# A change to a kernel

A Trainium2 kernel in raw Bass. Each change is traced through the code before it is run; then its result is given, and at the end why.

## The inputs

From the reference program:

~~~python
D_MODEL = 1024
BATCH = 1
SEQ = 512
DEPTH = 1
SB_HEADS = 16
SB_HEAD_DIM = 64
SB_WIDTH = SB_HEADS * SB_HEAD_DIM
RET_HEADS = 4
RET_QK_DIM = 256
RET_V_DIM = 2 * RET_QK_DIM
RET_QK_WIDTH = RET_HEADS * RET_QK_DIM
RET_V_WIDTH = RET_HEADS * RET_V_DIM
N_BRANCH = 2
BLOCK = 128
D_FF = -(-8 * D_MODEL // (3 * 256)) * 256
ROPE_BASE = 10000.0
EPS = 1e-6
N_MOD = 6
IN_SPLITS = (SB_WIDTH, 2 * SB_WIDTH, 3 * SB_WIDTH,
             3 * SB_WIDTH + RET_QK_WIDTH,
             3 * SB_WIDTH + 2 * RET_QK_WIDTH,
             3 * SB_WIDTH + 2 * RET_QK_WIDTH + RET_V_WIDTH,
             3 * SB_WIDTH + 2 * RET_QK_WIDTH + 2 * RET_V_WIDTH)
IN_WIDTH = 3 * SB_WIDTH + 2 * RET_QK_WIDTH + 2 * RET_V_WIDTH + N_BRANCH * D_MODEL
CHUNK = 64
D_MIX = D_MODEL
A_HEADS = 8
A_HEAD_DIM = 64
A_WIDTH = A_HEADS * A_HEAD_DIM
IDX_HEADS = 8
IDX_DIM = 32
TOPK_MAX = 256
B_HEADS = 4
B_KEY_DIM = 64
B_VAL_DIM = 128
B_WIDTH = B_HEADS * B_VAL_DIM
B_KEY_WIDTH = B_HEADS * B_KEY_DIM
def setup_inputs(seed=0):
    out = dict(first_inputs(seed))
    for name, value in second_inputs(seed + 1).items():
        if name != "x":
            out[name + "_2"] = value
    return out
def setup_inputs(seed=0):
    import zlib
    import numpy as np
    out = dict(_drawn_inputs(seed))
    spreads = {}
    factors = {'g_norm1': 2.819,
     'b_branch': 8.0,
     'g_norm2': 2.822,
     'b_gate_2': 8.0,
     'gla_norm_2': 6.794,
     'rel_bias_2': 3.732,
     'norm_ffn_2': 3.945,
     'norm_final_2': 2.834}
    for name, (base, spread) in spreads.items():
        noise = np.random.default_rng([zlib.crc32(name.encode()), seed]).standard_normal(out[name].shape)
        drawn = base * np.exp(spread * noise) if base else spread * noise
        out[name] = jnp.asarray(drawn.astype(out[name].dtype))
    for name, factor in factors.items():
        out[name] = (out[name] * factor).astype(out[name].dtype)
    return out
~~~

## The kernel

This version passes the check below. Parts that the changes do not touch are left out, as marked.

~~~python
import math
from contextlib import ExitStack
import numpy as np
import concourse.bass as bass
from concourse import mybir
F32 = mybir.dt.float32
F32R = mybir.dt.float32r
ALU = mybir.AluOpType
ACTF = mybir.ActivationFunctionType
AX = mybir.AxisListType
P = 128
S = 512
D = 1024
KT = D // P
# ... lines 15 to 22 left out
NROWS = 118
# ... lines 24 to 52 left out
class Queue:
    def __init__(self, name):
        self.name, self.ops, self.n, self.seen = name, [], 0, {}
    def put(self, fn, *after, count=True):
        need = {}
        for sem, value in flat(after):
            if self.seen.get(sem, 0) < value:
                need[sem] = max(need.get(sem, 0), value)
        self.seen.update(need)
        self.n += count
        self.ops.append((need, fn, self.name if count else None, 1))
        return (self.name, self.n) if count else None
    def last(self):
# ... lines 66 to 78 left out
        self.items, self.users, self.at, self.busy = items, [[] for _ in items], 0, [False] * len(items)
    def free(self):
        return not all(self.busy)
    def take(self):
        while all(self.busy):
            Ring.more()
        while self.busy[self.at % len(self.items)]:
            self.at += 1
        i = self.at % len(self.items)
        self.at += 1
        self.busy[i] = True
        return i, self.items[i], self.users[i]
    def give(self, i, *tokens):
        assert self.busy[i]
        self.busy[i] = False
        self.users[i] = list(tokens)
def program(nc, a, out, scratch):
    pe, dve, act, pool, sp = (Queue(n) for n in ("pe", "dve", "act", "pool", "sp"))
    dma_count = {}
    def dma(q, sem, fn, *after):
        need = {}
        for s_, v in flat(after):
            if q.seen.get(s_, 0) < v:
                need[s_] = max(need.get(s_, 0), v)
        q.seen.update(need)
        dma_count[sem] = dma_count.get(sem, 0) + 16
        q.ops.append((need, fn, sem, 16))
        return (sem, dma_count[sem])
    def fence():
        return [q.last() for q in (pe, dve, act, pool)]
    base = ExitStack()
    def sb(name, shape, dt=F32, ctx=base):
        return ctx.enter_context(nc.sbuf_tensor(name, shape, dt))
    V, A_, G, T_ = nc.vector, nc.scalar, nc.gpsimd, nc.tensor
    with base:
        bank = [base.enter_context(nc.psum_tensor(f"bank{i}", [P, S], F32)) for i in range(8)]
        GB, ZB, CB, OB = Ring(bank[0:3]), Ring(bank[3:5]), Ring(bank[5:7]), Ring(bank[7:8])
        STG = Ring([sb(f"stg{i}", [P, 2048]) for i in range(3)])
        WH = [sb(f"wh{i}", [P, 1024], F32R) for i in range(3)]
        WL = [sb(f"wl{i}", [P, 1024], F32R) for i in range(3)]
        WU = Ring(list(zip(WH, WL)))
        TMP = Ring([sb(f"tmp{i}", [P, S]) for i in range(8)])
        ident = sb("ident", [P, P])
        matf = sb("matf", [P, 4, P])
        matr = sb("matr", [P, 3, P], F32R)
        col = sb("col", [P, NROWS])
        mod = sb("mod", [P, 48])
        small = sb("small", [P, 320])
        XR = sb("XR", [P, KT, S])
        hH = sb("hH", [P, KT, S], F32R)
        hL = sb("hL", [P, KT, S], F32R)
        SQ = sb("SQ", [P, S])
        scol = [0]
        def cell(n):
# ... lines 133 to 143 stand in the diff
        z, zb, u = ZB.take()
        t = pe.put(lambda: T_.transpose(zb[:, 0:NROWS], rows[0:NROWS, 0:P], ident[0:NROWS, 0:NROWS]), t_rows, t_mats)
        t_col = dve.put(lambda: V.tensor_copy(col[:, :], zb[:, 0:NROWS]), t)
        ZB.give(z, t_col)
        TMP.give(i_rows, t)
        def C(name, k):
            j = ROWS[name][0] + k
            return col[:, j:j + 1]
        pair = sb("pair", [P, KT, 2])
        t_pair = dve.put(lambda: V.memset(pair[:, :, 0:1], 1.0))
        t_pair = [t_pair, dve.put(lambda: V.tensor_tensor(pair[:, :, 1], col[:, 88:96], col[:, 88:96], ALU.mult), t_col)]
        cact = cell(8)
        t_cact = act.put(lambda: A_.activation(cact, col[:, 0:8], ACTF.Silu), t_col)
        e6 = cell(1)
        t_eps = dve.put(lambda: V.memset(e6, EPS))
        blocks, jobs = [], []
        def wblock(src, kn, cols):
            blocks.append({"src": src, "kn": kn, "cols": cols, "loaded": False})
            return len(blocks) - 1
        def wcols(w, c0, cols=256, k0=0, kn=8):
            v = w[0] if len(w.shape) == 3 else w
            v = v.rearrange("(k p) c -> p k c", p=P)
            return wblock([(0, v[:, k0:k0 + kn, c0:c0 + cols])], kn, cols)
        def load(b):
            if b >= len(blocks) or blocks[b]["loaded"]:
                return
            blk = blocks[b]
            blk["loaded"] = True
            i, st, users = STG.take()
            view = st[:, 0:blk["kn"] * blk["cols"]].rearrange("p (k c) -> p k c", k=blk["kn"])
            toks = []
            for c0, src in blk["src"]:
                n = src.shape[2]
                toks.append(dma(sp, f"d_w{i}_{len(toks)}", lambda c0=c0, n=n, src=src: nc.sync.dma_start(view[:, :, c0:c0 + n], src), users))
            blk.update(slot=i, view=view, tok=toks, uses=[])
        def done_with(b, tok, last):
            blocks[b]["uses"].append(tok)
            if last:
                STG.give(blocks[b]["slot"], *blocks[b]["uses"])
        leng = [pool]
        def job(b, half, fn, by="c", last=None, raw=False):
            jobs.append({"b": b, "half": half, "fn": fn, "by": by, "raw": raw, "last": (half == 1) if last is None else last, "leng": leng[0]})
        def prep(j):
            b = j["b"]
            load(b)
            for n in (b + 1, b + 2):
                if n < len(blocks) and not blocks[n]["loaded"] and STG.free():
                    load(n)
            if j["raw"]:
                j["raw"](j)
                return
            blk = blocks[b]
            i, (wh, wl), users = WU.take()
            kn, cols = blk["kn"], blk["cols"]
            if j["by"] == "c":
                w = cols // 2 if cols > 128 else cols
                src = blk["view"][:, :, j["half"] * w:(j["half"] + 1) * w]
                kk, ww = kn, w
            else:
                kk, ww = min(2, kn - 2 * j["half"]), cols
                src = blk["view"][:, 2 * j["half"]:2 * j["half"] + kk, :]
            h = wh[:, 0:kk * ww].rearrange("p (k c) -> p k c", k=kk)
            lo = wl[:, 0:kk * ww].rearrange("p (k c) -> p k c", k=kk)
            th = act.put(lambda: A_.activation(h, src, ACTF.Copy), blk["tok"], users)
            if j["leng"] is pool:
                tl = pool.put(lambda: G.tensor_tensor(lo, src, h, ALU.subtract), th, users)
            else:
                tl = dve.put(lambda: V.tensor_tensor(lo, src, h, ALU.subtract), th, users)
            done_with(b, tl, j["last"])
            j.update(slot=i, h=h, l=lo, tok=[th, tl])
        def gemm(ps, w, xs, first, last, w0=0, x0=0, n=None, c0=0, after=()):
            tok = None
            for k in range(n):
                wh, wl = w["h"][:, w0 + k, c0:c0 + P], w["l"][:, w0 + k, c0:c0 + P]
                xh, xl = xs["h"](x0 + k), xs["l"](x0 + k)
                dep = [w["tok"], xs["tok"][x0 + k], after]
                pe.put(lambda wh=wh, xh=xh, k=k: T_.matmul(ps, wh, xh, start=(first and k == 0), stop=False), dep, count=False)
                pe.put(lambda wh=wh, xl=xl: T_.matmul(ps, wh, xl, start=False, stop=False), count=False)
                end = k == n - 1
                tok = pe.put(lambda wl=wl, xh=xh, st=(last and k == n - 1): T_.matmul(ps, wl, xh, start=False, stop=st), count=end)
                slot()
            return tok
        def acts(H, L, n):
            return {"h": lambda k: H[:, k, :], "l": lambda k: L[:, k, :], "H": H, "L": L, "tok": [None] * n}
        def split(src, x, k, tok, eh=act, el=dve, free=()):
            H, L = x["h"](k), x["l"](k)
            if eh is act:
                th = act.put(lambda: A_.activation(H, src, ACTF.Copy), tok, free)
            else:
                th = dve.put(lambda: V.tensor_copy(H, src), tok, free)
            if el is dve:
                tl = dve.put(lambda: V.tensor_tensor(L, src, H, ALU.subtract), tok, th, free)
            else:
                tl = pool.put(lambda: G.tensor_tensor(L, src, H, ALU.subtract), tok, th, free)
            x["tok"][k] = [th, tl]
            return tl
        fore = []
        def more():
            if later:
                flush()
# ... lines 244 to 255 left out
        rate = [0.0, 0.0]
        side = []
        def slot():
            if side and next(side[0], True):
                side.pop(0)
            rate[1] += rate[0]
            while rate[1] >= 1:
                rate[1] -= 1
                advance()
        later = []
        def due():
            for x in list(later):
                if x[0] <= 0:
                    later.remove(x)
                    x[1]()
                else:
                    x[0] -= 1
        def flush():
            while later:
                later.pop(0)[1]()
        def need(key):
            while key not in hold:
                more()
            return hold[key]
        def finish():
            flush()
            n = 0
# ... lines 283 to 289 stand in the diff
            return todo, steps
        plan = []
        def stage(steps=0):
            for j in jobs:
                plan.append(("job", j, steps))
            jobs.clear()
        def do(fn):
            plan.append(("do", fn, 0))
        h = acts(hH, hL, KT)
        hold = {}
        def ada_steps(j):
            blk = blocks[j["b"]]
# ... lines 302 to 314 stand in the diff
                for _ in j["steps"]:
                    pass
# ... lines 317 to 364 stand in the diff
        masks = sb("masks", [P, 3, S], ctx=phs)
        def load_masks():
            hold["mask"] = dma(pool, "d_mask", lambda: G.dma_start(masks[:, :, :], a["k_masks"][:, :, :]), fence())
        do(load_masks)
        osH = sb("osH", [P, KT, S], F32R, ctx=phs)
        osL = sb("osL", [P, KT, S], F32R, ctx=phs)
        QT = Ring([sb(f"q{i}", [P, S], ctx=phs) for i in range(3)])
        KTi = Ring([sb(f"k{i}", [P, S], ctx=phs) for i in range(3)])
        VT = Ring([sb(f"v{i}", [P, S], ctx=phs) for i in range(3)])
        ZS = Ring([sb(f"zs{i}", [P, S], ctx=phs) for i in range(5)])
        SPR = Ring([(sb(f"sph{i}", [P, S], F32R, ctx=phs), sb(f"spl{i}", [P, S], F32R, ctx=phs)) for i in range(5)])
        osb = acts(osH, osL, KT)
        phs_first = [None]
        def evac_fm(ring, scale, psg, tok, eng=None, alias=()):
            i, dst, users = ring.take()
            if eng is act:
                t = act.put(lambda: A_.activation(dst[:, :], psg[:, :], ACTF.Copy, scale=scale), tok, users, alias)
            else:
                t = dve.put(lambda: V.tensor_scalar(dst[:, :], psg[:, :], scale, None, ALU.mult), tok, users, alias)
            return i, dst, t
        def to_tokens(src, dst, tok, free, eng=dve, rows_=P):
            z, zb, users = ZB.take()
            for i in range(4):
                t = pe.put(lambda i=i: T_.transpose(zb[:, i * P:i * P + rows_], src[0:rows_, i * P:(i + 1) * P], ident[0:rows_, 0:rows_]),
                           tok, users, count=(i == 3))
            zv = zb[:, :].rearrange("p (i c) -> p i c", i=4)[:, :, 0:rows_]
            if eng is dve:
                t2 = dve.put(lambda: V.tensor_copy(dst, zv), t, free)
            else:
                t2 = act.put(lambda: A_.activation(dst, zv, ACTF.Copy), t, free)
            ZB.give(z, t2)
            return t, t2
        PATS = [(2, [(0, 2, 0), (1, 2, 256)]), (1, [(0, 1, 0), (0, 3, 384)]), (1, [(1, 1, 0), (1, 3, 384)]),
                (0, [(0, 0, 0)]), (0, [(1, 0, 0)])]
        def both_tables():
            act.put(lambda: A_.preload_act_table_set("natural_log_exp_and_others"), count=False)
        def attend_pair(p, q, k):
            if p == 0:
                both_tables()
            (qi, qt, tq), (ki, kt, tk) = q, k
            zs, sps = {}, {}
            where = {}
            def softplus(n):
                zi, zt, t2, jt, tt = zs[n]
# ... lines 409 to 415 stand in the diff
                z, zb, users = ZB.take()
                t = None
                for (hh, j, off) in secs:
                    w = S - P * j
                    where[hh, j] = (n, off)
                    t = pe.put(lambda hh=hh, j=j, off=off, w=w, zb=zb: T_.matmul(
                        zb[:, off:off + w], kt[64 * hh:64 * hh + 64, j * P:(j + 1) * P], qt[64 * hh:64 * hh + 64, j * P:S],
                        start=True, stop=True), tq, tk, users, t if m == 2 else None)
                zi, zt, us = ZS.take()
                t1 = dve.put(lambda zt=zt, zb=zb, m=m: V.scalar_tensor_tensor(zt[:, :], zb[:, :], 0.125, masks[:, m, :], ALU.mult, ALU.add), t, us, hold["mask"])
                ZB.give(z, t1)
                jt, tt, us = TMP.take()
                t2 = act.put(lambda tt=tt, zt=zt: A_.activation(tt[:, :], zt[:, :], ACTF.Abs), t1, us)
                t2 = act.put(lambda tt=tt: A_.activation(tt[:, :], tt[:, :], ACTF.Exp, scale=-1.0), t2)
                t2 = act.put(lambda tt=tt: A_.activation(tt[:, :], tt[:, :], ACTF.Ln, bias=1.0), t2)
                zs[n] = (zi, zt, t2, jt, tt)
                yield
                if n > 1:
                    softplus(n - 2)
                yield
            softplus(len(PATS) - 2)
            yield
            softplus(len(PATS) - 1)
            yield
            yield
            tqk = pe.last()
            pend = []
            for n, (m, secs) in enumerate(PATS):
                c, cb, users = CB.take()
                for (hh, j, off) in secs:
                    w = S - P * j
                    ops = []
                    for jj in range(j, 4):
                        nn, o2 = where[hh, jj]
                        w2 = S - P * jj
                        for half in (1, 2):
                            ops.append((TRI if jj == j else NEG1, sps[nn][half][:, o2:o2 + w2], off + w - w2, w2, sps[nn][3]))
                    for e, (mat, mov, o3, w2, td) in enumerate(ops):
                        t = pe.put(lambda mat=mat, mov=mov, o3=o3, w2=w2, e=e, ne=len(ops), cb=cb: T_.matmul(
                            cb[:, o3:o3 + w2], mat, mov, start=(e == 0), stop=(e == ne - 1)), td, t_mr, users, count=(e == len(ops) - 1))
                zi, zt = zs[n][:2]
                t1 = dve.put(lambda zt=zt, cb=cb: V.tensor_tensor(zt[:, :], cb[:, :], zt[:, :], ALU.add), t)
                CB.give(c, t1)
# ... lines 459 to 462 left out
            for n in sps:
                SPR.give(sps[n][0], pe.last())
# ... lines 465 to 469 left out
            for hh in range(2):
                for j in range(4):
                    n, off = where[hh, j]
                    w = S - P * j
                    t = pe.put(lambda hh=hh, j=j, n=n, off=off, w=w: T_.matmul(
# ... lines 475 to 485 left out
            tl = split(tt[:, :], osb, p, t1, eh=act, el=pool)
            TMP.give(jt, tl)
            yield
        pairs = {}
        def sb_job(kind, p):
            def fn(j):
                g, gb, users = GB.take()
                t = gemm(gb[:, :], j, h, True, True, n=KT, after=users)
                WU.give(j["slot"], t)
                if kind == "q":
                    pairs[p, "q"] = evac_fm(QT, 1.0, gb, t, act)
                    GB.give(g, pairs[p, "q"][2])
                elif kind == "k":
                    pairs[p, "k"] = evac_fm(KTi, 1.0, gb, t, act)
                    GB.give(g, pairs[p, "k"][2])
                else:
                    jt, tt, us = TMP.take()
                    t1 = act.put(lambda: A_.activation(tt[:, :], gb[:, :], ACTF.Copy), t, us)
                    GB.give(g, t1)
# ... lines 505 to 509 left out
                    later.append([1, turn])
                    fore.append(attend_pair(p, pairs[p, "q"], pairs[p, "k"]))
# ... lines 512 to 514 left out
        for p2 in range(4):
            bs = [wcols(w_in, base_ + p2 * 256) for base_ in ()]
            for kind, b0 in (("q", 0), ("k", 1024), ("v", 2048)):
                b = wcols(w_in, b0 + p2 * 256)
                job(b, 0, sb_job(kind, 2 * p2))
                job(b, 1, sb_job(kind, 2 * p2 + 1))
                if ada_left:
                    f0 = ada_left.pop(0)
                    job(wcols(a["w_ada"], f0 * P), 0, ada_job(f0), last=True, raw=ada_prep)
            stage(1)
        O_RQ, O_RK, O_RV, O_RG, O_BR = 3072, 4096, 5120, 7168, 9216
        def gate_sb(f):
            def fn(j):
                g, gb, users = GB.take()
                t = gemm(gb[:, :], j, h, True, True, n=KT, after=users)
                WU.give(j["slot"], t)
                t1 = act.put(lambda: A_.activation(XR[:, f, :], gb[:, :], ACTF.Sigmoid, bias=C("b_branch", f)), t)
                GB.give(g, t1)
# ... lines 533 to 537 left out
        for f2 in range(4):
            b = wcols(w_in, O_BR + f2 * 256)
            job(b, 0, gate_sb(2 * f2))
            job(b, 1, gate_sb(2 * f2 + 1))
            if ada_left:
                f0 = ada_left.pop(0)
                job(wcols(a["w_ada"], f0 * P), 0, ada_job(f0), last=True, raw=ada_prep)
        stage(1.0)
        do(finish)
        def proj_sb(f):
            def fn(j):
                g, gb, users = GB.take()
                t = gemm(gb[:, :], j, osb, True, True, n=KT, after=users)
                WU.give(j["slot"], t)
                t1 = dve.put(lambda: V.tensor_tensor(XR[:, f, :], gb[:, :], XR[:, f, :], ALU.mult), t, xr_tok[f])
                GB.give(g, t1)
                xr_tok[f] = t1
            return fn
        for f2 in range(4):
            b = wcols(a["w_proj_sb"], f2 * 256)
            job(b, 0, proj_sb(2 * f2))
            job(b, 1, proj_sb(2 * f2 + 1))
        stage()
# ... lines 561 to 563 left out
        do(new_phase)
# ... lines 565 to 568 left out
        def load_decay():
            hold["rot"] = dma(pool, "d_rot", lambda: G.dma_start(cosr[:, :, :], a["k_rot"][:, :, :]), alias[0])
            hold["dec"] = dma(pool, "d_dec", lambda: G.dma_start(decay[:, :, :], a["k_decay"][:, :, :]), alias[0])
        do(load_decay)
        RG = Ring([sb("rg0", [P, 4, S], ctx=phr)])
        ACC = sb("ACC", [P, KT, S], ctx=phr)
# ... lines 575 to 578 left out
        RQ = Ring([sb(f"rq{i}", [P, 2, S], ctx=phv) for i in range(2)])
        RK = Ring([sb(f"rk{i}", [P, 2, S], ctx=phv) for i in range(2)])
        RV = Ring([sb(f"rv{i}", [P, 4, S], ctx=phv) for i in range(2)])
# ... lines 582 to 584 left out
        def rot_job(what, hh, half, pair_={}):
            def fn(j):
                g, gb, users = GB.take()
                t = gemm(gb[:, :], j, h, True, True, n=KT, after=users)
# ... lines 589 to 592 left out
                g0, gb0, t0 = pair_["a"]
                i, dst, us = (RQ if what == "q" else RK).take()
                parts = []
                reads0, reads1 = [], []
                for o in range(2):
                    jt, ta, u1 = TMP.take()
                    r0 = dve.put(lambda ta=ta, o=o: V.tensor_tensor(ta[:, :], gb0[:, :], cosr[:, o, :], ALU.mult), t0, hold["rot"], u1)
                    jt2, tb, u2 = TMP.take()
                    r1 = dve.put(lambda tb=tb, o=o: V.tensor_tensor(tb[:, :], gb[:, :], cosr[:, 1 - o, :], ALU.mult), t, u2)
                    tt = pool.put(lambda ta=ta, tb=tb, o=o: G.tensor_tensor(dst[:, o, :], ta[:, :], tb[:, :], ALU.subtract if o == 0 else ALU.add), r0, r1, us, alias[0])
                    TMP.give(jt, tt)
                    TMP.give(jt2, tt)
                    parts.append(tt)
                GB.give(g0, r0)
                GB.give(g, r1)
                hd[hh, what] = (i, dst, parts)
            return fn
        def rv_job(hh, d):
            def fn(j):
                g, gb, users = GB.take()
                t = gemm(gb[:, :], j, h, True, True, n=KT, after=users)
                WU.give(j["slot"], t)
                jt, tt, us = TMP.take()
                t1 = act.put(lambda: A_.activation(tt[:, :], gb[:, :], ACTF.Copy), t, us)
                GB.give(g, t1)
                if d == 0:
                    i, dst, u2 = RV.take()
                    hd[hh, "v"] = (i, dst, [], list(flat([u2, alias[0]])))
                i, dst, toks, fr = hd[hh, "v"]
                def turn():
                    t2, t3 = to_tokens(tt, dst[:, :, d * P:(d + 1) * P], t1, fr, eng=act)
                    TMP.give(jt, t2)
                    toks.append(t3)
                later.append([1, turn])
                if hh == 3 and d == 3:
                    fore.append(retain(hh))
            return fn
        def rg_job(hh, d):
            def fn(j):
                g, gb, users = GB.take()
                t = gemm(gb[:, :], j, h, True, True, n=KT, after=users)
                WU.give(j["slot"], t)
                if d == 0:
                    i, dst, u2 = RG.take()
                    hd[hh, "g"] = (i, dst, [], list(flat([u2, alias[0]])))
                i, dst, toks, fr = hd[hh, "g"]
                t1 = act.put(lambda: A_.activation(dst[:, d, :], gb[:, :], ACTF.Silu), t, fr)
                GB.give(g, t1)
                toks.append(t1)
                if d == 3 and hh < 3:
                    fore.append(retain(hh))
            return fn
        RPAT = [[(0, 0)], [(1, 0), (3, 384)], [(2, 0)]]
        def rsqrt_rows(sq, tok, n, pause=0):
            o, ob, users = OB.take()
            for i in range(4):
                t = pe.put(lambda i=i: T_.matmul(ob[:, i:i + 1], sq[:, i * P:(i + 1) * P], ONEC, start=True, stop=True), tok, users, t_mats, count=(i == 3))
# ... lines 650 to 657 left out
        def spread_steps(o, ob, sums, tok, n, extra=None, pause=0):
            act.put(lambda: A_.preload_act_table(ACTF.Sqrt), count=False)
            ci, (v, w), cu = rcell.take()
            if extra is None:
                t1 = act.put(lambda: A_.activation(v, sums, ACTF.Sqrt, bias=e6, scale=1.0 / n), tok, t_eps, cu)
            else:
                t1 = dve.put(lambda: V.scalar_tensor_tensor(w, sums, 1.0 / n, extra[0], ALU.mult, ALU.add), tok, extra[1], cu)
# ... lines 665 to 667 left out
            for i in range(4):
                t3 = dve.put(lambda i=i: V.tensor_scalar(tt[:, i * P:(i + 1) * P], ident[:, :], w[:, i:i + 1], None, ALU.mult), t2, us, t_mats)
            for _ in range(pause):
                yield
            for i in range(4):
                t4 = pe.put(lambda i=i: T_.matmul(ob[:, i * P:(i + 1) * P], ONES, tt[:, i * P:(i + 1) * P], start=True, stop=True), t3, t1, count=(i == 3))
            TMP.give(jt, t4)
            rcell.give(ci, t3)
            return o, ob, t4
# ... lines 677 to 679 left out
        def retain(hh):
# ... lines 681 to 685 left out
            for n, secs in enumerate(RPAT):
                z, zb, users = ZB.take()
                for (j, off) in secs:
                    w = S - P * j
                    for kk in range(2):
                        t = pe.put(lambda j=j, off=off, w=w, kk=kk, zb=zb: T_.matmul(
                            zb[:, off:off + w], k[:, kk, j * P:(j + 1) * P], q[:, kk, j * P:S], start=(kk == 0), stop=(kk == 1)),
                            tq, tk, users, count=(kk == 1))
                jt, tt, us = TMP.take()
                for (j, off) in secs:
                    w = S - P * j
                    t1 = dve.put(lambda tt=tt, zb=zb, off=off, w=w: V.tensor_tensor(tt[:, off:off + w], zb[:, off:off + w], decay[:, hh, 0:w], ALU.mult), t, us, hold["dec"])
                    sc[j] = (tt, off, t1)
                ZB.give(z, t1)
                held.append(jt)
# ... lines 701 to 705 left out
            for d in range(4):
                c, cb, users = CB.take()
                for j in range(4):
                    tt, off, ts = sc[j]
                    w = S - P * j
                    t = pe.put(lambda tt=tt, off=off, j=j, w=w, d=d, cb=cb: T_.matmul(
                        cb[:, j * P:S], v[:, j, d * P:(d + 1) * P], tt[:, off:off + w], start=(j == 0), stop=(j == 3)),
                        ts, tv, users, count=(j == 3))
                jt, tt, us = TMP.take()
                t1 = act.put(lambda tt=tt, cb=cb: A_.activation(tt[:, :], cb[:, :], ACTF.Square), t, us)
                t2 = dve.put(lambda d=d, cb=cb: V.tensor_tensor(g[:, d, :], cb[:, :], g[:, d, :], ALU.mult), t, tg, t1)
                CB.give(c, t1, t2)
                if d == 0:
                    t3 = dve.put(lambda tt=tt: V.tensor_copy(SQ[:, :], tt[:, :]), t1, SQU[0])
                else:
                    t3 = pool.put(lambda tt=tt: G.tensor_tensor(SQ[:, :], SQ[:, :], tt[:, :], ALU.add), t1, t3)
# ... lines 722 to 733 left out
            for d in range(4):
                t4 = dve.put(lambda d=d: V.tensor_tensor(g[:, d, :], g[:, d, :], rsb[:, :], ALU.mult), t)
                tl = split(g[:, d, :], orx, d, t4, eh=act, el=dve, free=[or_free[0], alias[0]])
                yield
            OB.give(o, t4)
            RG.give(gi, tl, orx["tok"])
            hold["or", hh] = True
        def pret_job(hh, f):
            def fn(j):
                if f == 0:
                    need(("or", hh))
                for e in range(2):
                    ff = f + e
                    g, gb, users = GB.take()
                    t = gemm(gb[:, :], j, orx, True, True, n=4, c0=e * P, after=users)
                    if hh == 0:
                        t1 = act.put(lambda ff=ff, gb=gb: A_.activation(ACC[:, ff, :], gb[:, :], ACTF.Copy), t, alias[0])
                    else:
                        t1 = dve.put(lambda ff=ff, gb=gb: V.tensor_tensor(ACC[:, ff, :], gb[:, :], ACC[:, ff, :], ALU.add), t, acc_tok[ff])
                    GB.give(g, t1)
# ... lines 754 to 759 left out
        def pret_jobs(hh):
            for c in range(2):
                b = wcols(a["w_proj_ret"], c * 512, cols=512, k0=4 * hh, kn=4)
                job(b, 0, pret_job(hh, 4 * c))
                job(b, 1, pret_job(hh, 4 * c + 2))
        def qk_jobs(hh):
            for what, o0 in (("q", O_RQ), ("k", O_RK)):
                b = wcols(w_in, o0 + hh * 256)
                job(b, 0, rot_job(what, hh, 0))
                job(b, 1, rot_job(what, hh, 1))
        def v_jobs(hh):
            for dd in range(2):
                b = wcols(w_in, O_RV + hh * 512 + dd * 256)
                job(b, 0, rv_job(hh, 2 * dd))
                job(b, 1, rv_job(hh, 2 * dd + 1))
        def g_jobs(hh):
            for dd in range(2):
                b = wcols(w_in, O_RG + hh * 512 + dd * 256)
                job(b, 0, rg_job(hh, 2 * dd))
                job(b, 1, rg_job(hh, 2 * dd + 1))
        for hh in range(3):
            qk_jobs(hh)
            v_jobs(hh)
            stage(0.55)
# ... lines 784 to 786 left out
            stage(0)
        qk_jobs(3)
        stage(0.9)
        g_jobs(3)
        v_jobs(3)
        stage(0.2)
        pret_jobs(2)
        stage(0.9)
        pret_jobs(3)
        stage(0)
        do(finish)
        phv.close()
        mH = sb("mH", [P, KT, S], F32R, ctx=phr)
        mL = sb("mL", [P, KT, S], F32R, ctx=phr)
        X2 = sb("X2", [P, 4, D], ctx=phr)
        mg = acts(mH, mL, KT)
        do(new_phase)
        do(lambda: hold.update(x=dma(act, "d_x2", lambda: A_.dma_start(X2[:, :, :], a["x"][0].rearrange("(i p) d -> p i d", p=P)), alias[0])))
        def gate_ret(f):
            def fn(j):
                g, gb, users = GB.take()
                t = gemm(gb[:, :], j, h, True, True, n=KT, after=users)
                WU.give(j["slot"], t)
                jt, tt, us = TMP.take()
                t1 = act.put(lambda: A_.activation(tt[:, :], gb[:, :], ACTF.Sigmoid, bias=C("b_branch", 8 + f)), t, us)
                GB.give(g, t1)
                t2 = dve.put(lambda: V.tensor_tensor(ACC[:, f, :], ACC[:, f, :], tt[:, :], ALU.mult), t1, acc_tok[f])
                TMP.give(jt, t2)
                t3 = dve.put(lambda: V.tensor_tensor(XR[:, f, :], ACC[:, f, :], XR[:, f, :], ALU.add), t2, xr_tok[f])
                split(XR[:, f, :], mg, f, t3, eh=act, el=dve, free=alias[0])
            return fn
        for f2 in range(4):
            b = wcols(w_in, O_BR + 1024 + f2 * 256)
            job(b, 0, gate_ret(2 * f2))
            job(b, 1, gate_ret(2 * f2 + 1))
        stage(0)
        def add_square(f, tok):
            jt, tt, us = TMP.take()
            t1 = act.put(lambda: A_.activation(tt[:, :], XR[:, f, :], ACTF.Square), tok, us)
            def sums():
                if f == 0:
                    hold["sum"] = OB.take()
                o, ob, users = hold["sum"]
                for i in range(4):
                    t = pe.put(lambda i=i: T_.matmul(ob[:, 2 * i:2 * i + 2], tt[:, i * P:(i + 1) * P], pair[:, f, :], start=(f == 0 and i == 0),
                                                     stop=(f == KT - 1 and i == 3), skip_group_check=True), t1, users, t_pair, count=(i == 3))
                TMP.give(jt, t)
                if f == KT - 1:
                    hold["sums"] = (o, ob, t)
            later.append([1, sums])
        def sums_by_token():
            flush()
            o, ob, t = hold["sums"]
            return o, ob, ob[:, 0:8].rearrange("p (i c) -> p i c", c=2), t
        def out_job(f):
            def fn(j):
                z, zb, users = ZB.take()
                for i in range(4):
                    tz = pe.put(lambda i=i: T_.transpose(zb[:, i * P:(i + 1) * P], X2[:, i, f * P:(f + 1) * P], ident[:, :]),
                                hold["x"], users, count=(i == 3))
                jt, tt, us = TMP.take()
                t2 = act.put(lambda: A_.activation(tt[:, :], zb[:, :], ACTF.Copy), tz, us)
                ZB.give(z, t2)
                g, gb, users = GB.take()
                t = gemm(gb[:, :], j, mg, True, True, n=KT, after=users)
                WU.give(j["slot"], t)
                t1 = dve.put(lambda: V.scalar_tensor_tensor(XR[:, f, :], gb[:, :], mod[:, 16 + f:17 + f], tt[:, :], ALU.mult, ALU.add), t, t2, mod_tok, mg["tok"][f])
                GB.give(g, t1)
# ... lines 855 to 858 left out
        for f2 in range(4):
            b = wcols(a["w_out"], f2 * 256)
            job(b, 0, out_job(2 * f2))
            job(b, 1, out_job(2 * f2 + 1))
        stage(0)
# ... lines 864 to 866 left out
        def norm_to_h(mult, shift, rst, key_tok):
            free = ("pe", pe.n)
            for k in range(KT):
                jt, tt, us = TMP.take()
                t = dve.put(lambda k=k, tt=tt: V.scalar_tensor_tensor(tt[:, :], XR[:, k, :], mult(k), rst, ALU.mult, ALU.mult), key_tok, xr_tok[k], us)
                last = t
                if shift is None:
                    tl = split(tt[:, :], h, k, t, eh=act, el=pool if k % 2 else dve, free=free)
                else:
                    H, L = h["h"](k), h["l"](k)
                    th = act.put(lambda k=k, tt=tt, H=H: A_.activation(H, tt[:, :], ACTF.Identity, bias=shift(k)), t, free)
                    tl = dve.put(lambda k=k, tt=tt, H=H, L=L: V.scalar_tensor_tensor(L, tt[:, :], shift(k), H, ALU.add, ALU.subtract), th, free)
                    h["tok"][k] = [th, tl]
                TMP.give(jt, tl)
            return last
        def norm2():
            o, ob, sm, t = sums_by_token()
            o, rsb, t = spread(o, ob, sm[:, :, 0], t, D)
            t_a = dve.put(lambda: V.scalar_tensor_tensor(A2, mod[:, 32:40], 1.0, col[:, 80:88], ALU.add, ALU.mult), mod_tok)
            OB.give(o, norm_to_h(lambda k: A2[:, k:k + 1], lambda k: mod[:, 24 + k:25 + k], rsb[:, :], [t, t_a]))
        do(norm2)
        def ffn(tag, wa, a0, wu, u0, wd, epilogue, tokens=False, x_in=h, n_free=0, factor=None):
# ... lines 889 to 891 left out
            f_x = {"h": lambda k: hH[:, k, :] if k < n_free else fH[:, k - n_free, :],
# ... lines 893 to 896 left out
            do(start)
            def au_job(which, t_, keep={}):
                def fn(j):
                    g, gb, users = GB.take()
                    t = gemm(gb[:, :], j, x_in, True, True, n=KT, after=users)
                    WU.give(j["slot"], t)
                    tf = need(factor) if factor else None
                    if which == "a":
                        jt, tt, us = TMP.take()
                        if factor:
                            t1 = dve.put(lambda: V.tensor_tensor(tt[:, :], gb[:, :], RT[:, :], ALU.mult), t, tf, us)
                            GB.give(g, t1)
                            t1 = act.put(lambda: A_.activation(tt[:, :], tt[:, :], ACTF.Silu), t1)
                            t1 = pool.put(lambda: G.tensor_tensor(tt[:, :], tt[:, :], RT[:, :], ALU.mult), t1)
                        else:
                            t1 = act.put(lambda: A_.activation(tt[:, :], gb[:, :], ACTF.Silu), t, us)
                            GB.give(g, t1)
# ... lines 914 to 917 left out
                    GB.give(g, t2)
                    tl = split(tt[:, :], f_x, t_, t2, eh=act, el=dve, free=st["free"])
                    TMP.give(jt, tl)
                return fn
            for lot, (f0, n) in enumerate(((0, FA), (FA, FT - FA))):
                for f2 in range(n // 2):
                    for which, w, c0 in (("a", wa, a0), ("u", wu, u0)):
                        b = wcols(w, c0 + (f0 + 2 * f2) * P)
                        job(b, 0, au_job(which, 2 * f2))
                        job(b, 1, au_job(which, 2 * f2 + 1))
                stage(1.5)
                do(finish)
                if not tokens:
                    bk = {}
                    def down_job(f, x0, n_, first, last, lot=lot):
                        def fn(j):
                            if first:
                                bk[f] = GB.take()
                            g, gb, users = bk[f]
                            t = gemm(gb[:, :], j, f_x, first, last, x0=x0, n=n_, after=users)
                            WU.give(j["slot"], t)
                            if last:
                                GB.give(g, epilogue(f, gb, t, lot))
                            if f == KT - 1 and last:
                                st["free"] = [t]
                        return fn
                    for f2 in range(4):
                        x0 = 0
                        for n_ in (((6, 6)) if n == 12 else (5, 5)):
                            b = wcols(wd, f2 * 256, k0=f0 + x0, kn=n_)
                            job(b, 0, down_job(2 * f2, x0, n_, x0 == 0, x0 + n_ == n))
                            job(b, 1, down_job(2 * f2 + 1, x0, n_, x0 == 0, x0 + n_ == n))
                            x0 += n_
                    stage(0)
                else:
                    bk = {}
                    def tok_job(ch, x0, n_, first, last, lot=lot, n=n):
                        def fn(j):
                            if first:
                                for i in range(4):
                                    ring = (GB, GB, GB, OB, ZB, ZB, CB, CB)[4 * (ch % 2) + i]
                                    bk[i] = (ring, *ring.take())
                            steps = [(kk, i) for kk in range(n_) for i in range(4)]
                            if last:
                                steps = [(kk, i) for i in range(4) for kk in range(n_)]
                            for kk, i in steps:
                                wh, wl = j["h"][:, kk, :], j["l"][:, kk, :]
                                if True:
                                    ring, g, gb, users = bk[i]
                                    xh, xl = (f_x[n_](x0 + kk)[:, i * P:(i + 1) * P] for n_ in "hl")
                                    s0, s1 = first and kk == 0, last and kk == n_ - 1
                                    pe.put(lambda gb=gb, xh=xh, wh=wh, s0=s0: T_.matmul(gb[:, :], xh, wh, start=s0, stop=False),
# ... lines 970 to 978 left out
                    for ch in range(2):
                        x0 = 0
# ... lines 981 to 991 left out
        def split_scaled(f, tok, g_, x, free):
            H, L = x["h"](f), x["l"](f)
            th = act.put(lambda: A_.activation(H, XR[:, f, :], ACTF.Copy, scale=g_), tok, free)
            tl = dve.put(lambda: V.scalar_tensor_tensor(L, XR[:, f, :], g_, H, ALU.mult, ALU.subtract), th, free)
            x["tok"][f] = [th, tl]
        RT = SQ
# ... lines 998 to 1008 left out
        def factors3():
# ... lines 1010 to 1013 left out
            t4 = dve.put(lambda: V.tensor_scalar(m1s, sm[:, :, 0], 1.0, None, ALU.mult), t)
            o, r2, t2 = yield from spread_steps(o, ob, sm[:, :, 1], t, D, extra=(m1c, t1), pause=7)
            t5 = dve.put(lambda: V.tensor_copy(RT[:, :], r2[:, :]), t2)
# ... lines 1017 to 1043 left out
        BIA = Ring([sb(f"bia{i}", [P, S], ctx=ph2) for i in range(2)])
# ... lines 1045 to 1075 left out
        def fm_job(dst, scale=1.0, key=None):
# ... lines 1077 to 1121 left out
        def select():
            for i in (1, 2, 3):
# ... lines 1124 to 1126 left out
                for hh in range(9):
                    last = got
# ... lines 1129 to 1164 left out
        def gla():
# ... lines 1166 to 1169 left out
            for r in range(2):
# ... lines 1171 to 1182 left out
                t3 = dve.put(lambda y=y, e=e: V.scalar_tensor_tensor(y[:, :], y[:, :], 0.0, e[:, :], ALU.max, ALU.add), t2)
                t4 = dve.put(lambda y=y, e=e: V.tensor_tensor_scan(e[:, :], reset[:, :], y[:, :], 0.0, ALU.mult, ALU.add), t3, tk2["reset"])
                yield
                ev = e[:, :].rearrange("p (c t) -> p c t", t=64)
                last = ev[:, :, 63:64]
                t5 = act.put(lambda r=r, last=last: A_.activation(decs[:, 8 * r:8 * r + 8], last, ACTF.Exp, scale=-1.0 / 16), t4)
# ... lines 1189 to 1210 left out
            for r in range(2):
# ... lines 1212 to 1241 left out
                for hh in range(2):
# ... lines 1243 to 1270 left out
                    t4 = act.put(lambda oo=oo, qq=qq: A_.activation(qq[:, :], oo[:, :], ACTF.Square), t3, uq)
# ... lines 1272 to 1330 left out
        def attn():
            items = [(hh, i) for hh in range(8) for i in range(4)]
            st, outb, biases = {}, {}, {}
            def load_bias(hh):
                jb, bias, ub = BIA.take()
                ap = bass.AP(scratch.tensor, hh * P * 640 + 127, [[639, P], [1, 512]])
                biases[hh] = (jb, bias, dma(sp, f"d_b{jb}", lambda: nc.sync.dma_start(bias[:, :], ap), ub, tk2["F"]))
            def logits(n):
# ... lines 1339 to 1342 left out
                jb, bias, tb = biases[hh]
# ... lines 1344 to 1358 left out
            def exps(n):
                jl, lg, w, t3 = st[n]
                t4 = act.put(lambda: A_.activation(lg[:, 0:w], lg[:, 0:w], ACTF.Exp, bias=nmx[:, n:n + 1], accum_out=rsm[:, n:n + 1]), t3)
                st[n] = [jl, lg, w, t4]
            def shares(n):
                jl, lg, w, t4 = st[n]
                r_ = rsm[:, n:n + 1]
                t5 = dve.put(lambda: V.reciprocal(r_, r_), t4)
# ... lines 1367 to 1448 left out
        XT = sb("XT", [P, 4, D], ctx=phl)
        GFB = sb("GFB", [P, D], ctx=phl)
# ... lines 1451 to 1470 left out
        def fin_epi(ch, i, gb, t, lot):
            dst = XT[:, i, ch * S:(ch + 1) * S]
# ... lines 1473 to 1492 left out
        def end(i, t2):
            t3 = dve.put(lambda: V.tensor_tensor(fd[:, i:i + 1], fs[:, i:i + 1], fs[:, 4 + i:5 + i], ALU.add), t2, hold["s", 0, i])
# ... lines 1495 to 1497 left out
            t4 = act.put(lambda: A_.activation(lo, lo, ACTF.Copy, scale=fr[:, i:i + 1]), t3, hold["x", 0, i])
            t5 = dve.put(lambda: V.scalar_tensor_tensor(hi, hi, fr[:, i:i + 1], GFB[:, S:2 * S], ALU.mult, ALU.mult), t3, hold["gfb"])
# ... lines 1500 to 1562 left out
~~~

## The check

Each version is built for the chip and then run in the instruction-level simulator with its race detector on. The run must end, and the outputs must be finite and agree with the reference within bounds. A version can fail by a data race, a semaphore race, a deadlock, NaN or inf, wrong values, a read of memory that it has not written, or a refusal by the build. The simulator fills memory that was never written with NaN and refuses most reads of bytes that still belong to an earlier tile.

## Change 1, to the kernel above

~~~diff
--- before.py
+++ after.py
@@ -133,11 +133,10 @@
             scol[0] += n
             assert scol[0] <= 320
             return small[:, scol[0] - n:scol[0]]
+        i_rows, rows, u = TMP.take()
+        t_rows = dma(act, "d_r", lambda: A_.dma_start(rows[0:NROWS, 0:P], a["rows"]))
         t_mats = [dma(act, "d_m0", lambda: A_.dma_start(ident[:, :], a["k_mats"][:, 0, :])),
                   dma(act, "d_m1", lambda: A_.dma_start(matf[:, :, :], a["k_mats"][:, 1:5, :]))]
-        i_rows, rows, u = TMP.take()
-        t_rows = []
-        t_rows.append(dma(act, "d_r", lambda: A_.dma_start(rows[0:NROWS, 0:P], a["rows"])))
         t_mr = dve.put(lambda: V.tensor_copy(matr[:, :, :], matf[:, 0:3, :]), t_mats)
         TRI, NEG1, ONE1 = (matr[:, n, :] for n in range(3))
         ONES, ONEC = matf[:, 2, :], matf[:, 2, 0:1]
@@ -283,7 +282,6 @@
             while fore:
                 advance()
                 n += 1
-            print("LEFT", n)
         def run(steps=0, drain=False):
             todo = list(jobs)
             jobs.clear()
@@ -302,13 +300,13 @@
             jt, tt, us = TMP.take()
             acc = tt[:, 0:256]
             t = dve.put(lambda: V.tensor_scalar(acc, blk["view"][:, 0, :], cact[:, 0:1], None, ALU.mult), blk["tok"], t_cact, us)
-            for k in range(1, KT):
+            for k in range(1, 5):
                 yield
                 t = dve.put(lambda k=k: V.scalar_tensor_tensor(acc, blk["view"][:, k, :], cact[:, k:k + 1], acc, ALU.mult, ALU.add), t)
-            done_with(j["b"], t, True)
             j["acc"] = (jt, tt, t)
         def ada_prep(j):
             j["steps"] = ada_steps(j)
+            j["now"] = not first_done
             side.append(j["steps"])
         def ada_job(f0):
             def fn(j):
@@ -317,48 +315,68 @@
                 jt, tt, t = j["acc"]
                 def sums(t0=t):
                     z, zb, users = ZB.take()
+                    blk = blocks[j["b"]]
                     for f in range(2):
-                        tok = pe.put(lambda f=f: T_.matmul(zb[:, f:f + 1], tt[:, f * P:(f + 1) * P], ONEC, start=True, stop=True), t0, users)
+                        for k in range(5, KT):
+                            pe.put(lambda f=f, k=k: T_.matmul(zb[:, f:f + 1], blk["view"][:, k, f * P:(f + 1) * P], cact[:, k:k + 1], start=(k == 5), stop=False),
+                                   blk["tok"], t_cact, users, count=False)
+                        tok = pe.put(lambda f=f: T_.matmul(zb[:, f:f + 1], tt[:, f * P:(f + 1) * P], ONEC, start=False, stop=True), t0, t_mats)
                     TMP.give(jt, tok)
+                    done_with(j["b"], tok, True)
                     r = ROWS["b_ada"][0] + f0
                     t = dve.put(lambda: V.tensor_tensor(mod[:, f0:f0 + 2], zb[:, 0:2], col[:, r:r + 2], ALU.add), tok, t_col)
                     mod_tok.append(t)
                     ZB.give(z, t)
-                later.append([1, sums])
+                if j["now"]:
+                    sums()
+                else:
+                    later.append([0, sums])
             return fn
         mod_tok = []
-        for f0 in range(0, 16, 2):
-            job(wcols(a["w_ada"], f0 * P), 0, ada_job(f0), last=True, raw=ada_prep)
-        stage()
         ph1 = ExitStack()
         phx = ExitStack()
         X = sb("X", [P, 4, D], ctx=phx)
-        t_x = dma(pool, "d_x", lambda: G.dma_start(X[:, :, :], a["x"][0].rearrange("(i p) d -> p i d", p=P)))
         ss, sd, rs = cell(4), cell(4), cell(4)
         A1 = cell(8)
-        def norm_first():
-            flush()
+        first_done = []
+        def load_x():
+            hold["x0"] = [dma(act, f"d_xx{i}", lambda i=i: A_.dma_start(X[:, i, :], a["x"][0, i * P:(i + 1) * P, :])) for i in range(4)]
+        def rows_first():
             for i in range(4):
                 for q in range(2):
-                    jt, tt, us = TMP.take()
                     dst = ss[:, i:i + 1] if q == 0 else sd[:, i:i + 1]
-                    t = act.put(lambda tt=tt, i=i, q=q, dst=dst: A_.activation(tt[:, :], X[:, i, q * S:(q + 1) * S], ACTF.Square, accum_out=dst), t_x, us)
-                    TMP.give(jt, t)
+                    t = act.put(lambda i=i, q=q, dst=dst: A_.activation(hH[:, i * 2 + q, :], X[:, i, q * S:(q + 1) * S], ACTF.Square, accum_out=dst), hold["x0"][i])
             t = dve.put(lambda: V.tensor_tensor(ss, ss, sd, ALU.add), t)
             t = act.put(lambda: A_.activation(sd, ss, ACTF.Sqrt, bias=e6, scale=1.0 / D), t, t_eps)
             t_rs = dve.put(lambda: V.reciprocal(rs, sd), t)
             tx = [dve.put(lambda i=i: V.tensor_scalar(X[:, i, :], X[:, i, :], rs[:, i:i + 1], None, ALU.mult), t_rs) for i in range(4)]
+            for k in range(KT):
+                g, gb, users = GB.take()
+                for i in range(4):
+                    t = pe.put(lambda i=i, k=k, gb=gb: T_.transpose(gb[:, i * P:(i + 1) * P], X[:, i, k * P:(k + 1) * P], ident[:, :]),
+                               tx[i], t_mats, users, count=(i == 3))
+                xn_tok.append(act.put(lambda k=k, gb=gb: A_.activation(XR[:, k, :], gb[:, :], ACTF.Copy), t))
+                GB.give(g, xn_tok[k])
+        xn_tok = []
+        def norm_first():
+            flush()
+            first_done.append(True)
             t_a = dve.put(lambda: V.scalar_tensor_tensor(A1, mod[:, 8:16], 1.0, col[:, 56:64], ALU.add, ALU.mult), mod_tok)
             for k in range(KT):
-                z, zb, users = (ZB, CB)[k % 2].take()
-                for i in range(4):
-                    t = pe.put(lambda i=i, k=k, zb=zb: T_.transpose(zb[:, i * P:(i + 1) * P], X[:, i, k * P:(k + 1) * P], ident[:, :]),
-                               tx[i], t_mats, users, count=(i == 3))
                 jt, tt, us = TMP.take()
-                t2 = act.put(lambda k=k, zb=zb, tt=tt: A_.activation(tt[:, :], zb[:, :], ACTF.Identity, bias=mod[:, k:k + 1], scale=A1[:, k:k + 1]), t, t_a, mod_tok, us)
-                (ZB, CB)[k % 2].give(z, t2)
-                tl = split(tt[:, :], h, k, t2, eh=dve, el=dve)
+                H, L = h["h"](k), h["l"](k)
+                th = act.put(lambda k=k, H=H: A_.activation(H, XR[:, k, :], ACTF.Identity, bias=mod[:, k:k + 1], scale=A1[:, k:k + 1]), xn_tok[k], t_a, mod_tok)
+                t2 = dve.put(lambda k=k, tt=tt: V.tensor_scalar(tt[:, :], XR[:, k, :], A1[:, k:k + 1], mod[:, k:k + 1], ALU.mult, ALU.add), xn_tok[k], us, t_a, mod_tok)
+                tl = dve.put(lambda tt=tt, H=H, L=L: V.tensor_tensor(L, tt[:, :], H, ALU.subtract), t2, th)
+                h["tok"][k] = [th, tl]
                 TMP.give(jt, tl)
+        do(load_x)
+        for f0 in range(0, 16, 2):
+            job(wcols(a["w_ada"], f0 * P), 0, ada_job(f0), last=True, raw=ada_prep)
+            if f0 == 6:
+                stage()
+                do(rows_first)
+        stage()
         do(norm_first)
         phx.close()
         phs = ExitStack()
@@ -409,7 +427,7 @@
                 si, (sh, sl), us = SPR.take()
                 t3 = dve.put(lambda: V.scalar_tensor_tensor(tt[:, :], zt[:, :], 0.0, tt[:, :], ALU.max, ALU.add), t2)
                 t4 = dve.put(lambda: V.tensor_copy(sh[:, :], tt[:, :]), t3, us)
-                t5 = dve.put(lambda: V.tensor_tensor(sl[:, :], tt[:, :], sh[:, :], ALU.subtract), t4, us)
+                t5 = pool.put(lambda: G.tensor_tensor(sl[:, :], tt[:, :], sh[:, :], ALU.subtract), t4, us)
                 TMP.give(jt, t5)
                 sps[n] = (si, sh, sl, t5)
             for n, (m, secs) in enumerate(PATS):
~~~

### Trace

1. The hunks, in order.
 - Hunk 1: the `rows` DMA (semaphore `d_r`) is issued before the two `t_mats` DMAs. `t_rows` becomes one token instead of a list.
 - Hunk 2: a `print` is removed.
 - Hunk 3: the DVE chain in `ada_steps` covers k = 0..4 instead of 0..7, `done_with` leaves it, and `j["now"]` is added.
 - Hunk 4: `sums` runs k = 5..7 on PE from the STG slot and releases that slot. X is loaded by four act DMAs (`d_xx0`..`d_xx3`). `rows_first` squares into hH, scales X and transposes through GB into XR. `norm_first` works from XR into hH/hL. The plan order changes.
 - Hunk 5: the low half `sl` of the softplus moves from DVE to Pool.

2. Hunk 1. Is the bare tuple legal where a list stood? `pe.put(..., t_rows, t_mats)` passes through `flat(after)`, and many calls pass a bare token (`t1`, `tok`). `i_rows, rows, u = TMP.take()` still precedes its DMA, and `TMP.give(i_rows, t)` still follows. Each DMA has its own semaphore, so the order of issue carries no dependency. Hunk 2 leaves `n` counted but unused, which is harmless.

3. The split sum, for f0 = 0.
 - DVE: k = 0 by `tensor_scalar`, then `range(1, 5)` gives k = 1..4.
 - PE: for f = 0, k = 5, 6, 7 with start, none, none into `zb[:, 0:1]`, then the ONEC matmul with `start=False, stop=True`. The same follows for f = 1 in column 1.
 - Total k: 5 + 3 = 8 = KT, each once.
 - Arithmetic: stationary `blk["view"][:, k, f*P:(f+1)*P]` is [128,128], moving `cact[:, k:k+1]` is [128,1], so the result is the sum over partitions of w·cact. That equals what the ONEC matmul makes of `acc`. All four operands are fp32, as in the earlier ONEC matmul.

4. Do the two groups in one bank disturb each other? The Trainium skill's PSUM page says `first_mm` clears the bits of the whole bank in the written quadrants, not the data. The f = 1 start comes after f = 0's stop and PE keeps order, so column 0 has already been summed and its data stays. Column 1's bit is set at k = 5, so later matmuls add. `sums` is a plain function, so no other matmul to that bank enters between. Closed.

5. Waits of the new matmuls. They wait `blk["tok"]` (weights landed), `t_cact` and `users` (the bank's earlier reader). The ONEC matmul waits `t0`, the last DVE step, and `t_mats`. `count=False` drops only the increment, while `need` is still recorded. The DVE add into `mod` waits `tok`. Closed by those arguments.

6. STG slot reuse. Before, the slot went back with the DVE token; now it is `done_with(j["b"], tok, True)` with one PE token. DVE also reads k = 0..4 of that slot: can the next DMA overwrite them early? The counted f = 1 matmul waits `t0`, and `t0` is the last of the DVE chain, so PE completion implies the DVE reads ended. PE's own reads finish in order before `tok`. Closed.

7. Could holding the slot longer starve `STG.take()`? In the opening run of eight ada jobs no `gemm` exists, so no `slot()` advanced the old generator early. The slot was freed inside the job, at `for _ in j["steps"]`. With `j["now"]` true (`first_done` is empty), `sums()` runs in that same job, so the free happens at the same job.
 In the attention stage the sequence is q0, q1, ada, k0, k1, ada. An ordinary block is freed in `prep` of its half 1, so few ada slots are held among the three. `later.append([0, sums])` is flushed by `more()` when a take finds the ring full. Look-ahead depth is in left-out lines, but loads go in block order and ada jobs stand three jobs apart. No starvation shows.

8. If an attention ada job is prepped before `norm_first`, `now` is true and `sums()` runs directly. Its tokens all exist by then, so only timing differs. For f0 = 0..14 the sums are all emitted before `norm_first`, so `mod[:, 0:16]` is written and `mod_tok` has eight tokens.

9. X load. `do(load_x)` is first in the plan, so `hold["x0"]` exists before `rows_first`, which is placed after f0 = 6. Each DMA fills X[:, i, :] (128 × 1024) from rows 128i..128i+127. Squares for i = 0, 3 wait `hold["x0"][i]`. `tx` on DVE waits `t_rs`, which follows Sqrt on act, which follows the add that waits the last square. Every X chunk has therefore landed and been read before the in-place scaling. No printed line still reads the removed `t_x`.

10. Squares into hH: index `i * 2 + q` runs 0..7, each [P, 512], so shapes match. Is F32R legal as an activation output? `split` writes H with activation Copy in that type, and the accumulator goes to fp32 cells. hH is overwritten later by `th` on act. `th` waits `xn_tok[k]`, an act count above that of all eight squares, so the write after write is ordered by a semaphore.

11. Transposes. For k = 0, 3, 7, GB slots 0, 0, 1 (of three) are taken. PE waits `tx[i]`, `t_mats` and the earlier act read in `users`. act copies to XR[:, k, :] after the counted fourth transpose. `xn_tok.append` precedes `GB.give(g, xn_tok[k])`, so the index is valid. The first write of XR is here.

12. `norm_first`. act: H = A1·XR + mod. DVE: tt = the same, with two fp32 pointer scalars, whose dtypes agree as the Trainium skill's Vector page requires. `tl` waits `t2` and `th`. L = tt − H repairs any difference in rounding between the engines. TMP's `us` is waited by `t2`. `t_a` and `mod_tok` are waited by both.

13. XR is later written in `gate_sb` by act, waiting only PE's `t`. Does DVE's `t2` read end first? PE's gemm waits `xs["tok"]`, which holds `tl`, later than `t2` on DVE and dependent on it. For all eight k this holds before act writes any XR slice. Closed.

14. X's memory is reused by `phs` tiles. The mask DMA waits `fence()`. QT and KTi writes follow a gemm that waited h. h followed `xn_tok`, which followed all transposes of X, so no reader of X is left behind. The new Pool write to `sl` comes after `t4`, deeper in that chain.

15. Hunk 5. Pool reads `tt` and `sh`, both SBUF, and writes F32R in SBUF, the operand form `prep` uses on Pool. It waits `t4` and `us`. PE waits `sps[nn][3]` = t5, and t5 implies t4, so both halves are ready. `TMP.give(jt, t5)` covers the DVE read through t4. A cycle is not possible among these, because every token waited on was issued earlier.

16. Weighing. No fault was found. The riskiest new access is PE's read of the STG slot in the deferred `sums`, closed by `done_with(j["b"], tok, True)` after the matmul that waits `t0`. What remains open is left-out scheduling code. The forecast is a pass.

Verdict before the run: it passes the check (chance of passing: 88 in 100).

### Result

The version passed the check.

## Why change 1 passed

A near version failed with a data race:

~~~text
RaceCondition: Single-core race (core 0)
READ(small) without proper synchronization with prior op WRITE(small) which is DVE instruction #61, but this READ is only synchronized with DVE instructions through #60.
Prior Instruction I-3328 : DVE TensorScalarPtr wait:S[s_dve]>=60 out=[dt.float32@small_set+21:[[320, 128], [1, 8]]] in=[dt.float32@mod_set+8:[[48, 128], [1, 8]], 1, dt.float32@col_set+56:[[118, 128], [1, 8]]] op0=AluOpType.add reverse0=False op1=AluOpType.mult reverse1=False apply_transpose=False is_tensor_scalar_addr=False is_scalar_tensor_tensor=True is_tensor_tensor_scan=False negate_second_output=False  update:S[s_dve]++1
[cut]
~~~

From that version to this one:

~~~diff
--- before.py
+++ after.py
@@ -367,5 +367,5 @@
                 H, L = h["h"](k), h["l"](k)
                 th = act.put(lambda k=k, H=H: A_.activation(H, XR[:, k, :], ACTF.Identity, bias=mod[:, k:k + 1], scale=A1[:, k:k + 1]), xn_tok[k], t_a, mod_tok)
-                t2 = dve.put(lambda k=k, tt=tt: V.tensor_scalar(tt[:, :], XR[:, k, :], A1[:, k:k + 1], mod[:, k:k + 1], ALU.mult, ALU.add), xn_tok[k], us)
+                t2 = dve.put(lambda k=k, tt=tt: V.tensor_scalar(tt[:, :], XR[:, k, :], A1[:, k:k + 1], mod[:, k:k + 1], ALU.mult, ALU.add), xn_tok[k], us, t_a, mod_tok)
                 tl = dve.put(lambda tt=tt, H=H, L=L: V.tensor_tensor(L, tt[:, :], H, ALU.subtract), t2, th)
                 h["tok"][k] = [th, tl]
~~~

The place most easily broken is `t2` in `norm_first`. It is a DVE instruction that reads `A1[:, k:k + 1]`, which DVE itself wrote in `t_a`, and `mod[:, k:k + 1]`, which DVE wrote in `sums`. Being on one queue does not order these; for `mod`, the wait that `t_a` itself makes on `mod_tok` already holds the DVE queue, so the wait that decides is the one on `t_a`. The Trainium skill's Vector page measures a per-partition scalar operand read stale when no semaphore stands between two consecutive DVE instructions, as `t_a` and the k = 0 `t2` are. The line that keeps it right ends `xn_tok[k], us, t_a, mod_tok)`.

The near version's line ended `xn_tok[k], us)`. Its message names the write: `scalar_tensor_tensor` into `small`, 8 columns wide, add then mult, with inputs `mod_set+8` and `col_set+56`. That is `t_a` writing A1, DVE instruction #61. The read was synchronized only through #60. The cut message does not print the reader, but `t2` is the only line that differs from the version that passed. Its first instance, k = 0, is the exposed one, because the k = 0 `tl` waits that `t2` and so holds DVE past #61. The `th` on act already waited `t_a`, but a wait on act does not hold DVE.

The rule comes from the message and the skill page. Elsewhere the split sum holds because the ONEC matmuls wait `t0` (the f = 0 one carries the wait, and the f = 1 one follows it on PE) and `tok` is the f = 1 matmul's, so `done_with(j["b"], tok, True)` frees the slot after both engines' reads.

On a chip. No chip run of this version is shown, and a pass in the simulator leaves that open.

The trace in hindsight. The forecast was right. Step 12 decided it: "`t_a` and `mod_tok` are waited by both" names the `t_a` wait that the near version lacked for `t2`; `mod_tok` was already waited on the DVE queue by `t_a`, whose printed wait is `S[s_dve]>=60`. The step did not say why a same-engine DVE wait is needed, and step 16 ranked the deferred `sums` as riskiest instead; the near run shows a DVE read of `A1` as a place that breaks.

Step 7 is loose rather than refuted: the look-ahead and `advance` stand partly in left-out lines, so its starvation argument was partly a guess. The pass settles that doubt for the simulator, along with the GB use in step 11 and the Pool operands in step 15.

The recounts hold: 5 + 3 = 8 terms, eight hH slices, GB slots 0, 0, 1 for k = 0, 3, 7, and eight `mod_tok` entries.

To carry over. When a DVE instruction newly reads per-partition scalars that an earlier DVE instruction wrote, check that its own wait list, or an earlier wait or explicit drain on the DVE queue, covers that writer's token; a wait that only another engine's sibling instruction makes does not serve.
